# Reordering of TensorE work in the token mixers: attention values and weight transposes against the last input block, and an earlier retention end state

A Trainium2 kernel in raw Bass, reviewed for correctness before it was run.

## The reference

~~~python
import math
import jax, jax.numpy as jnp
from jax import lax
import numpy as np
D_MODEL = 1024
BATCH = 1
SEQ = 128
DEPTH = 2
DEC_BATCH = 1
DEC_SEQ = 128
PAST_LEN = 128
GRID_W = 64
EPS = 1e-6
MIN_GATE = 1e-30
ROPE_BASE = 10000.0
Q_BLOCK = 128
H_DA = 8
DA_QK = 32
DA_V = 64
H_RET = 4
RET_DK = 64
RET_DV = 64
RET_CHUNK = 64
H_HG = 4
HG_DK = 64
HG_DV = 64
HG_CHUNK = 16
D_DA_QK = H_DA * 2 * DA_QK
D_DA_V = H_DA * DA_V
D_RET_QK = H_RET * RET_DK
D_RET_V = H_RET * RET_DV
D_HG_K = H_HG * HG_DK
D_HG_V = H_HG * HG_DV
IN_SPLITS = (D_DA_QK, D_DA_QK, D_DA_V,
             D_RET_QK, D_RET_QK, D_RET_V, D_RET_V,
             D_HG_K, D_HG_K, D_HG_K, D_HG_V, D_HG_V)
D_IN = 2 * D_DA_QK + D_DA_V + 2 * D_RET_QK + 2 * D_RET_V + 3 * D_HG_K + 2 * D_HG_V
D_MIX = D_DA_V + D_RET_V + D_HG_V
N_EXPERTS = 16
N_GROUPS = 4
EXPERTS_PER_GROUP = 4
TOP_K = 2
D_EXPERT = 512
MASKED_SCORE = -2.0
kernel_name = "hybrid_diffusion_prefix_step"
def rmsnorm(x, w):
    xf = x.astype(jnp.float32)
    y = xf * lax.rsqrt(jnp.mean(xf * xf, axis=-1, keepdims=True) + EPS)
    return (y * w.astype(jnp.float32)).astype(x.dtype)
def _split_columns(h):
    parts, start = [], 0
    for size in IN_SPLITS:
        parts.append(h[..., start:start + size])
        start += size
    return parts
def rope_tables(n_tokens):
    rows = n_tokens // GRID_W
    pos_r = jnp.repeat(jnp.arange(rows, dtype=jnp.float32), GRID_W)
    pos_c = jnp.tile(jnp.arange(GRID_W, dtype=jnp.float32), rows)
    n_freq = DA_QK // 4
    inv = ROPE_BASE ** (-jnp.arange(n_freq, dtype=jnp.float32) / n_freq)
    ang = jnp.concatenate([pos_r[:, None] * inv, pos_c[:, None] * inv], axis=-1)
    return jnp.cos(ang), jnp.sin(ang)
def apply_rope(x, cos, sin):
    xp = x.reshape(*x.shape[:-1], DA_QK // 2, 2)
    x1, x2 = xp[..., 0], xp[..., 1]
    c = cos[None, :, None, None, :].astype(x.dtype)
    s = sin[None, :, None, None, :].astype(x.dtype)
    return jnp.stack([x1 * c - x2 * s, x1 * s + x2 * c], axis=-1).reshape(x.shape)
def diff_attention(q, k, v, lam):
    B, Lq = q.shape[0], q.shape[1]
    nb = Lq // Q_BLOCK
    qb = q.reshape(B, nb, Q_BLOCK, *q.shape[2:]).swapaxes(0, 1)
    scale = DA_QK ** -0.5
    def block(qblk):
        s = jnp.einsum('bqhrd,bkhrd->brhqk', qblk, k, preferred_element_type=jnp.float32) * scale
        p = jax.nn.softmax(s, axis=-1)
        w = (p[:, 0] - lam * p[:, 1]).astype(v.dtype)
        return jnp.einsum('bhqk,bkhd->bqhd', w, v)
    out = lax.map(block, qb)
    return out.swapaxes(0, 1).reshape(B, Lq, *v.shape[2:])
def chunk_recurrence(q, k, v, log_a, s0, chunk):
    f32 = jnp.float32
    B, H, L, _ = q.shape
    n = L // chunk
    rs = lambda t: t.astype(f32).reshape(B, H, n, chunk, t.shape[-1])
    q, k, v, la = rs(q), rs(k), rs(v), rs(log_a)
    b = jnp.cumsum(la, axis=-2)
    b_end = b[..., -1:, :]
    mask = jnp.tril(jnp.ones((chunk, chunk), dtype=bool))[:, :, None]
    diff = b[..., :, None, :] - b[..., None, :, :]
    decay = jnp.where(mask, jnp.exp(jnp.minimum(diff, 0.0)), 0.0)
    if la.shape[-1] == 1:
        scores = jnp.einsum('bhncd,bhnsd->bhncs', q, k) * decay[..., 0]
    else:
        scores = jnp.einsum('bhncd,bhnsd,bhncsd->bhncs', q, k, decay)
    o_intra = jnp.einsum('bhncs,bhnse->bhnce', scores, v)
    kv = jnp.einsum('bhncd,bhnce->bhnde', k * jnp.exp(b_end - b), v)
    a_chunk = jnp.exp(b_end[..., 0, :])
    def step(S, inp):
        a_c, kv_c = inp
        return a_c[..., :, None] * S + kv_c, S
    s_fin, s_prev = lax.scan(step, s0.astype(f32),
                             (jnp.moveaxis(a_chunk, 2, 0), jnp.moveaxis(kv, 2, 0)))
    s_prev = jnp.moveaxis(s_prev, 0, 2)
    o_inter = jnp.einsum('bhncd,bhnde->bhnce', q * jnp.exp(b), s_prev)
    return (o_intra + o_inter).reshape(B, H, L, v.shape[-1]), s_fin
def bidir_recurrence(q, k_f, k_b, v, la_f, la_b, s0_f, s0_b, chunk):
    flip = lambda t: jnp.flip(t, axis=2)
    o_f, s_f = chunk_recurrence(q, k_f, v, la_f, s0_f, chunk)
    o_b, s_b = chunk_recurrence(flip(q), flip(k_b), flip(v), flip(la_b), s0_b, chunk)
    return o_f + flip(o_b), s_f, s_b
def token_mixers(hn, l, p, ctx):
    f32 = jnp.float32
    B, L, _ = hn.shape
    proj = jnp.einsum('bld,de->ble', hn, p['w_in'][l])
    (da_q, da_k, da_v, r_q, r_k, r_v, r_g, g_q, g_ff, g_fb, g_i, g_g) = _split_columns(proj)
    lam_init = 0.8 - 0.6 * math.exp(-0.3 * l)
    lp = p['da_lambda'][l].astype(f32)
    lam = jnp.exp(jnp.sum(lp[0] * lp[1])) - jnp.exp(jnp.sum(lp[2] * lp[3])) + lam_init
    q = rmsnorm(da_q.reshape(B, L, H_DA, 2, DA_QK), p['da_qnorm'][l])
    k = rmsnorm(da_k.reshape(B, L, H_DA, 2, DA_QK), p['da_knorm'][l])
    v = da_v.reshape(B, L, H_DA, DA_V)
    if ctx is None:
        o_da = diff_attention(q, k, v, lam)
        s_ret0 = jnp.zeros((B, 2, H_RET, RET_DK, RET_DV), f32)
        s_hg0 = jnp.zeros((B, 2, H_HG, HG_DK, HG_DV), f32)
    else:
        ctx_k, ctx_v, s_ret0, s_hg0 = ctx
        cos, sin = rope_tables(L)
        q = apply_rope(q, cos, sin)
        k_lat = apply_rope(k, cos, sin)
        o_da = diff_attention(q, jnp.concatenate([k_lat, ctx_k.astype(k_lat.dtype)], axis=1),
                              jnp.concatenate([v, ctx_v.astype(v.dtype)], axis=1), lam)
    o_da = rmsnorm(o_da, p['da_subln'][l]) * (1.0 - lam_init)
    to_heads = lambda t, h, d: t.reshape(B, L, h, d).transpose(0, 2, 1, 3)
    rq = to_heads(r_q, H_RET, RET_DK)
    rk = to_heads(r_k, H_RET, RET_DK) * (RET_DK ** -0.5)
    rv = to_heads(r_v, H_RET, RET_DV)
    log_gamma = -jnp.exp(p['ret_decay'][l].astype(f32))
    la = lambda g: jnp.broadcast_to(g[None, :, None, None], (B, H_RET, L, 1))
    o_ret, sr_f, sr_b = bidir_recurrence(rq, rk, rk, rv, la(log_gamma[0]), la(log_gamma[1]),
                                         s_ret0[:, 0], s_ret0[:, 1], RET_CHUNK)
    o_ret = o_ret.transpose(0, 2, 1, 3).astype(hn.dtype)
    o_ret = rmsnorm(o_ret, p['ret_norm'][l]) * jax.nn.silu(r_g.reshape(B, L, H_RET, RET_DV))
    p_lb = jax.nn.softmax(p['hg_lb'].astype(f32), axis=0)
    lb = (jnp.cumsum(p_lb, axis=0) - p_lb[0])[l].reshape(H_HG, 1, HG_DK)
    hq = to_heads(jax.nn.silu(g_q), H_HG, HG_DK)
    zf = to_heads(g_ff, H_HG, HG_DK).astype(f32)
    zb = to_heads(g_fb, H_HG, HG_DK).astype(f32)
    log_f = lambda z: jnp.log(jnp.maximum(lb + (1.0 - lb) * jax.nn.sigmoid(z), MIN_GATE))
    one_minus_f = lambda z: (1.0 - lb) * jax.nn.sigmoid(-z)
    hv = to_heads(g_i, H_HG, HG_DV)
    o_hg, sh_f, sh_b = bidir_recurrence(hq, one_minus_f(zf), one_minus_f(zb), hv, log_f(zf), log_f(zb),
                                        s_hg0[:, 0], s_hg0[:, 1], HG_CHUNK)
    o_hg = o_hg.transpose(0, 2, 1, 3).astype(hn.dtype)
    o_hg = rmsnorm(o_hg, p['hg_norm'][l]) * jax.nn.silu(g_g.reshape(B, L, H_HG, HG_DV))
    mixed = jnp.concatenate([o_da.reshape(B, L, D_DA_V), o_ret.reshape(B, L, D_RET_V),
                             o_hg.reshape(B, L, D_HG_V)], axis=-1)
    out = jnp.einsum('blm,md->bld', mixed, p['w_out'][l])
    if ctx is None:
        return out, (k, v, jnp.stack([sr_f, sr_b], axis=1), jnp.stack([sh_f, sh_b], axis=1))
    return out, None
def moe(h, l, p):
    f32 = jnp.float32
    B, L, _ = h.shape
    scores = jax.nn.sigmoid(jnp.einsum('bld,de->ble', h, p['w_router'], preferred_element_type=f32))
    sel = scores + p['router_bias'].astype(f32)
    group_score = jnp.sum(lax.top_k(sel.reshape(B, L, N_GROUPS, EXPERTS_PER_GROUP), TOP_K)[0], axis=-1)
    best_group = jnp.argmax(group_score, axis=-1)
    in_group = best_group[..., None] == jnp.arange(N_GROUPS)
    masked = jnp.where(jnp.repeat(in_group, EXPERTS_PER_GROUP, axis=-1), sel, MASKED_SCORE)
    _, idx = lax.top_k(masked, TOP_K)
    w = jnp.take_along_axis(scores, idx, axis=-1)
    w = w / jnp.sum(w, axis=-1, keepdims=True)
    gate = jnp.sum(jax.nn.one_hot(idx, N_EXPERTS, dtype=f32) * w[..., None], axis=-2)
    hg = jnp.einsum('bld,edf->blef', h, p['w_gate'][l])
    hu = jnp.einsum('bld,edf->blef', h, p['w_up'][l])
    act = jax.nn.silu(hg) * hu
    return jnp.einsum('blef,ble,efd->bld', act, gate.astype(act.dtype), p['w_down'][l])
def layer(x, cond, l, p, ctx):
    mod = jnp.einsum('...d,de->...e', jax.nn.silu(cond), p['w_ada'][l]) + p['b_ada'][l]
    mod = mod.reshape(-1, 1, 6 * D_MODEL)
    sh1, sc1, g1, sh2, sc2, g2 = jnp.split(mod, 6, axis=-1)
    hn = rmsnorm(x, p['norm_mix'][l]) * (1.0 + sc1) + sh1
    mix, ctx_tensors = token_mixers(hn, l, p, ctx)
    x = x + g1 * mix
    hn = rmsnorm(x, p['norm_ffn'][l]) * (1.0 + sc2) + sh2
    x = x + g2 * moe(hn, l, p)
    return x, ctx_tensors
def setup_inputs(seed: int = 0) -> dict:
    key = jax.random.key(seed)
    ks = jax.random.split(key, 32)
    nrm = lambda k, shape, s=1.0: s * jax.random.normal(k, shape, jnp.float32)
    ret_base = -(5.0 + jnp.arange(H_RET, dtype=jnp.float32)) * math.log(2.0)
    return {
        "x_prompt": nrm(ks[0], (BATCH, SEQ, D_MODEL)),
        "x_sample": nrm(ks[1], (DEC_BATCH, DEC_SEQ, D_MODEL)),
        "cache_k": nrm(ks[2], (DEC_BATCH, DEPTH, PAST_LEN, H_DA, 2, DA_QK)),
        "cache_v": nrm(ks[3], (DEC_BATCH, DEPTH, PAST_LEN, H_DA, DA_V)),
        "state_ret": nrm(ks[4], (DEC_BATCH, DEPTH, 2, H_RET, RET_DK, RET_DV), 0.5),
        "state_hgrn": nrm(ks[5], (DEC_BATCH, DEPTH, 2, H_HG, HG_DK, HG_DV), 0.5),
        "c": nrm(ks[6], (DEC_BATCH, D_MODEL)),
        "c_ctx": nrm(ks[7], (D_MODEL,)),
        "w_in": nrm(ks[8], (DEPTH, D_MODEL, D_IN), D_MODEL ** -0.5),
        "w_out": nrm(ks[9], (DEPTH, D_MIX, D_MODEL), D_MIX ** -0.5),
        "w_ada": nrm(ks[10], (DEPTH, D_MODEL, 6 * D_MODEL), 0.5 * D_MODEL ** -0.5),
        "b_ada": nrm(ks[11], (DEPTH, 6 * D_MODEL), 0.01),
        "norm_mix": 1.0 + nrm(ks[12], (DEPTH, D_MODEL), 0.01),
        "norm_ffn": 1.0 + nrm(ks[13], (DEPTH, D_MODEL), 0.01),
        "da_qnorm": 1.0 + nrm(ks[14], (DEPTH, DA_QK), 0.01),
        "da_knorm": 1.0 + nrm(ks[15], (DEPTH, DA_QK), 0.01),
        "da_lambda": nrm(ks[16], (DEPTH, 4, DA_QK), 0.1),
        "da_subln": 1.0 + nrm(ks[17], (DEPTH, DA_V), 0.01),
        "ret_decay": ret_base + nrm(ks[18], (DEPTH, 2, H_RET), 0.1),
        "ret_norm": 1.0 + nrm(ks[19], (DEPTH, RET_DV), 0.01),
        "hg_lb": nrm(ks[20], (DEPTH, D_HG_K), 0.1),
        "hg_norm": 1.0 + nrm(ks[21], (DEPTH, HG_DV), 0.01),
        "w_router": nrm(ks[22], (D_MODEL, N_EXPERTS), D_MODEL ** -0.5),
        "router_bias": nrm(ks[23], (N_EXPERTS,), 0.01),
        "w_gate": nrm(ks[24], (DEPTH, N_EXPERTS, D_MODEL, D_EXPERT), D_MODEL ** -0.5),
        "w_up": nrm(ks[25], (DEPTH, N_EXPERTS, D_MODEL, D_EXPERT), D_MODEL ** -0.5),
        "w_down": nrm(ks[26], (DEPTH, N_EXPERTS, D_EXPERT, D_MODEL), D_EXPERT ** -0.5),
    }
def reference(x_prompt, x_sample, cache_k, cache_v, state_ret, state_hgrn, c, c_ctx,
              w_in, w_out, w_ada, b_ada, norm_mix, norm_ffn, da_qnorm, da_knorm, da_lambda,
              da_subln, ret_decay, ret_norm, hg_lb, hg_norm, w_router, router_bias,
              w_gate, w_up, w_down):
    p = dict(w_in=w_in, w_out=w_out, w_ada=w_ada, b_ada=b_ada, norm_mix=norm_mix,
             norm_ffn=norm_ffn, da_qnorm=da_qnorm, da_knorm=da_knorm, da_lambda=da_lambda,
             da_subln=da_subln, ret_decay=ret_decay, ret_norm=ret_norm, hg_lb=hg_lb,
             hg_norm=hg_norm, w_router=w_router, router_bias=router_bias,
             w_gate=w_gate, w_up=w_up, w_down=w_down)
    x = x_prompt
    ks_, vs_, srs_, shs_ = [], [], [], []
    for l in range(DEPTH):
        x, (k_l, v_l, sr_l, sh_l) = layer(x, c_ctx, l, p, None)
        ks_.append(k_l)
        vs_.append(v_l)
        srs_.append(sr_l)
        shs_.append(sh_l)
    y_prompt = x
    new_cache_k = jnp.stack(ks_, axis=1)
    new_cache_v = jnp.stack(vs_, axis=1)
    new_state_ret = jnp.stack(srs_, axis=1)
    new_state_hgrn = jnp.stack(shs_, axis=1)
    x = x_sample
    for l in range(DEPTH):
        x, _ = layer(x, c, l, p, (cache_k[:, l], cache_v[:, l], state_ret[:, l], state_hgrn[:, l]))
    y_sample = x
    return (y_prompt, y_sample, new_cache_k, new_cache_v, new_state_ret, new_state_hgrn)
_drawn_inputs = setup_inputs
def setup_inputs(seed=0):
    import zlib
    import numpy as np
    out = dict(_drawn_inputs(seed))
    spreads = {}
    factors = {'state_hgrn': 4.72,
     'norm_mix': 2.701,
     'da_qnorm': 4.52,
     'da_knorm': 14.134,
     'da_subln': 32.592,
     'ret_norm': 31.296,
     'hg_norm': 26.56,
     'cache_k': 8.0,
     'norm_ffn': 4.935,
     'router_bias': 3.422}
    for name, (base, spread) in spreads.items():
        noise = np.random.default_rng([zlib.crc32(name.encode()), seed]).standard_normal(out[name].shape)
        drawn = base * np.exp(spread * noise) if base else spread * noise
        out[name] = __import__('jax').numpy.asarray(drawn.astype(out[name].dtype))
    for name, factor in factors.items():
        out[name] = (out[name] * factor).astype(out[name].dtype)
    return out
~~~

## The kernel before

This version passed the check below.

Parts that the change does not touch are left out, as marked.

~~~python
import itertools
import math
from contextlib import ExitStack
import numpy as np
import concourse.bass as bass
from concourse import mybir
from concourse.alu_op_type import AluOpType as ALU
P = 128
D = 1024
KC = D // P
L = 2
NG = 2
D_IN = 3840
NH, DQ, DV = 8, 32, 64
HR, DR = 4, 64
NE, DE = 16, 512
KE = DE // P
SLOTS = 64
EPS = 1e-6
NLV = 7
N_ROW = 392
RING = 8
N_SLOTS = 13
HOME = {"eP": 8, "wT": 9, "qc": 10, "ra": 11, "kd": 12}
TURN_ORDER = ((10, 2, 3, 4, 5, 11, 12, 6, 7, 0, 1),
              (10, 4, 5, 6, 7, 11, 12, 0, 1, 2, 3))
KEPT = ("e0", "kc", "es", "wT", "e1", "hn", "xy", "fa")
TURN_LOADS = 12
KEPT_AT = 3
KH = KC // 2
BLK = 512
FAR = 1024.0
IN_BLOCKS = (("f", 2816, 512), ("q", 2560, 256), ("a", 0, 512), ("b", 512, 512),
             ("i", 3328, 512), ("r", 1536, 512), ("v", 1024, 512), ("s", 2048, 512))
IN_AT = {name: sum(n for _, _, n in IN_BLOCKS[:i]) for i, (name, _, _) in enumerate(IN_BLOCKS)}
ADA_BEHIND = ((2, 3, 3, 3, 3, 2, 4, 4), (0, 0, 3, 3, 3, 2, 0, 0))
AT_CHANGE = 5
FIRST_SLOT = (0, 2)
T_Q, T_K, T_V, T_RV, T_RG, T_GI, T_GG = 0, 512, 1024, 1536, 1792, 2048, 2304
T_OF = {"a": T_Q, "b": T_K, "v": T_V, "s": T_RV, "i": T_GI}
N_TOK = 2560
LN_LOW = 2.0 ** -60
GRID_W = 64
def host_constants():
# ... lines 45 to 62 left out
    ang = np.concatenate([np.repeat(np.arange(rows), GRID_W)[:, None] * inv, np.tile(np.arange(GRID_W), rows)[:, None] * inv], -1)
# ... lines 64 to 67 left out
    c["over"] = np.tile(np.array([[-1.0] + [float(i * SLOTS) for i in range(1, NG * P // SLOTS)]]), (P, 1))
    c["slot"] = np.tile(np.arange(SLOTS)[None], (P, 1))
    c["token"] = np.tile(np.arange(NG * P)[None] - FAR, (P, 1))
    c["rank4"] = np.tile(np.arange(4, 0, -1)[None], (P, 1))
    c["rank16"] = np.tile(np.arange(NE, 0, -1)[None], (P, 1))
    li = [0.8 - 0.6 * math.exp(-0.3 * l) for l in range(L)]
    c["lami"] = np.tile(np.array([[a, 1.0 - a] for a in li]).reshape(1, -1), (P, 1))
# ... lines 75 to 102 left out
TURNS = NE // 2
SECTIONS = [f"{w}{l}" for l in range(L) for w in "LTA"] + ["end"]
# ... lines 105 to 153 left out
def build(nc, io, known, final=False):
    f32 = mybir.dt.float32
    AF = mybir.ActivationFunctionType
    AX = mybir.AxisListType.X
# ... lines 158 to 161 left out
    with ExitStack() as ctx:
        sems = {}
        def S(name):
            if name not in sems:
                sems[name] = ctx.enter_context(nc.semaphore(name))
            return sems[name]
        def sb(name, *shape):
            return ctx.enter_context(nc.sbuf_tensor(name, [P, *shape], f32))
        ps = ctx.enter_context(nc.psum_tensor("ps", [P, 8, BLK], f32))
# ... lines 171 to 177 left out
        C = {}
# ... lines 179 to 213 left out
        X, Y = xy[:, 0], xy[:, 1]
        fa = sb("fa", 2 * HR * NG * P)
        F = fa[:, 0:HR * NG * P].rearrange("p (h t) -> p h t", h=HR)
        A = fa[:, HR * NG * P:2 * HR * NG * P].rearrange("p (g h t) -> p g h t", g=NG, h=HR)
# ... lines 218 to 230 left out
        roundsi = ctx.enter_context(nc.sbuf_tensor("roundsi", [P, L + 1], mybir.dt.int32))
        blocksi = ctx.enter_context(nc.sbuf_tensor("blocksi", [P, L + 1], mybir.dt.int32))
        rowno = [ctx.enter_context(nc.sbuf_tensor(f"rowno{i}", [P, 1], mybir.dt.int32)) for i in range(2)]
# ... lines 234 to 278 left out
        ADA = {"x": (0, 1), "g": (2, 5), "y": (3, 4)}
        EARLY = [(0, "x", k) for k in range(KC)]
        IN_CHANGE = [(1, "g", k) for k in range(AT_CHANGE)]
        LATER = [[(0, "g", k) for k in range(KC)] + [(0, "y", k) for k in range(KC)] + [(1, "x", k) for k in range(KC)],
# ... lines 283 to 377 left out
        def _(pe):
# ... lines 379 to 463 left out
            for l in range(L):
# ... lines 465 to 541 left out
                    for k in range(KC):
                        col = 256 * a + P * hp
                        last = mm(ps[:, b, 256 * hp:256 * (hp + 1)], ring[:, ss[k // KH], k % KH, col:col + P], hnT[:, k, :], start=(k == 0), stop=(k == KC - 1))
                        if not (hp and k == KC - 1):
                            pay(last)
                    if hp:
                        last.then_inc(c.fills(b, "projP", "r", a), 1)
                        if a:
                            owed.extend(ss)
                    return b
                def by_token(name, g, half, ss, b=None):
                    b = next_bank() if b is None else b
                    for k in range(KH):
                        last = mm(ps[:, b, :], hnT[:, KH * half + k, tok(g)], ring[:, ss[half], k, :], start=(half == 0 and k == 0), stop=(half == 1 and k == KH - 1))
                        if not (half and k == KH - 1):
                            pay(last)
                    if half:
                        last.then_inc(c.fills(b, "projP", name, g), 1)
                    if g:
                        owed.append(ss[half])
                    return b
                def diagonal(g):
                    pe.wait_ge(c.of("hq"), c.at("hq"))
                    b = 4 + 2 * g
                    pe.wait_ge(S(f"bank{b}_free"), c.claim(b))
                    for h in range(HR):
                        last = mm(ps[:, b, h * P:(h + 1) * P], X[:, h, tok(g)], Y[:, h, tok(g)], start=True, stop=True)
                    last.then_inc(c.fills(b, "hD", g), 1)
                def level(g, lv):
                    b = 4 + 2 * g
                    for r in range(2):
                        pe.wait_ge(S(f"bank{b + r}_free"), c.claim(b + r))
                    pe.wait_ge(c.of("hX", g, lv), c.at("hX", g, lv))
                    pe.wait_ge(c.of("hY", g, lv), c.at("hY", g, lv))
                    for h in range(HR):
                        for r, (keys, queries) in enumerate(((X, Y), (Y, X))):
                            q = slice(64 * r, 64 * r + 64)
                            to = ps[:, b + r, 64 * h:64 * (h + 1)].rearrange("p (n b) -> p n b", b=1 << lv)
                            moving = half_blocks(queries[q, h:h + 1, tok(g)], lv, 1 - r).rearrange("p o n b -> p (o n) b")
                            last = mm(to, keys[q, h, tok(g)], moving, start=True, stop=True)
                            if h == HR - 1:
                                last.then_inc(c.fills(b + r, "hS", g, lv, r), 1)
                            else:
                                pay(last)
                def hg_values(g):
                    pe.wait_ge(c.of("projS", "i", g), c.at("projS", "i", g))
                    if g:
                        pe.wait_ge(c.of("hM", g), c.at("hM", g))
                    b = next_bank()
                    pe.wait_ge(c.of("hA", g, NLV - 1), c.at("hA", g, NLV - 1))
                    for h in range(HR):
                        to = ps[:, b, h * DR:(h + 1) * DR]
                        last = mm(to, A[:, g, h, :], proj[:, g, T_GI + h * DR:T_GI + (h + 1) * DR], start=True, stop=not g)
                        if g:
                            last = mm(to, F[:, h, tok(g)], s0h[:, h, :], start=False, stop=True)
                    last.then_inc(c.fills(b, "ho", g), 1)
                def hg_keys():
                    pe.wait_ge(c.of("hM", 0), c.at("hM", 0))
                    bank_of_transposes(("hkd",), [F[:, h, tok(0)] for h in range(HR)], next(turn_of_banks))
                def end_state(i, name, vals):
                    b = 2
                    pe.wait_ge(S(f"bank{b}_free"), c.claim(b))
                    pe.wait_ge(c.of(name + "kdS"), c.at(name + "kdS"))
                    for h in range(HR):
                        last = mm(ps[:, b, h * DR:(h + 1) * DR], kd[:, i, h, :], proj[:, 0, vals + h * DR:vals + (h + 1) * DR], start=True, stop=True)
                    last.then_inc(c.fills(b, name + "state"), 1)
                def da_transposes(g):
                    pe.wait_ge(c.of("qkn", g), c.at("qkn", g))
                    bank_of_transposes(("daqT", g), [proj[:, g, T_Q + m * P:T_Q + (m + 1) * P] for m in range(4)], next(turn_of_banks))
                    bank_of_transposes(("dakT", g), [proj[:, g, T_K + m * P:T_K + (m + 1) * P] for m in range(4)], next(turn_of_banks))
                def da_scores(g, p):
                    nk, nm = 1 + g, 4 // (1 + g)
                    for j in range(4):
                        pe.wait_ge(S(f"bank{4 + j}_free"), c.claim(4 + j))
                    pe.wait_ge(c.of("qT", g), c.at("qT", g))
                    pe.wait_ge(c.of("kT", g), c.at("kT", g))
                    if g:
                        pe.wait_ge(c.of("kTc", g), c.at("kTc", g))
                    for mi in range(nm):
                        m = p * nm + mi
                        for j in range(4):
                            q = slice(DQ * j, DQ * (j + 1))
                            keys = cT[q, m].rearrange("p a t -> p (a t)") if g else kTs[q, m]
                            last = mm(ps[:, 4 + j, mi * nk * P:(mi + 1) * nk * P], qT[q, g, m, :], keys, start=True, stop=True)
                            if mi == nm - 1:
                                last.then_inc(c.fills(4 + j, "score", g, p, j), 1)
                def da_weights(g, p):
                    s, n = eslot(g, p), (1 + g) * P
                    pe.wait_ge(c.of("wP", g, p), c.at("wP", g, p))
                    for i in range(2):
                        srcs = [eP[:, s, 2 * hd * n + i * P:2 * hd * n + (i + 1) * P] if g else eP[:, s, 2 * (4 * i + hd) * n:(2 * (4 * i + hd) + 1) * n] for hd in range(4)]
                        bank_of_transposes(("wPT", g, p, i), srcs, next(turn_of_banks))
                def da_values(g, p):
                    s, n = eslot(g, p), 8 // (1 + g)
                    pe.wait_ge(c.of("projS", "v", g), c.at("projS", "v", g))
                    b = next_bank()
                    for i in range(2):
                        if c.of("wT", g, p, i) is not S(f"bank{b}_free"):
                            pe.wait_ge(c.of("wT", g, p, i), c.at("wT", g, p, i))
                    for hd in range(n):
                        h = n * p + hd
                        for part in range(1 + g):
                            val = ctxv[:, h * DV:(h + 1) * DV] if part else proj[:, g, T_V + h * DV:T_V + (h + 1) * DV]
                            last = mm(ps[:, b, hd * DV:(hd + 1) * DV], wT[:, s, part * BLK + hd * P:part * BLK + (hd + 1) * P], val, start=(part == 0), stop=(part == g))
                    last.then_inc(c.fills(b, "dao", g, p), 1)
                def ret_scores(g):
                    for hl in range(2):
                        pe.wait_ge(S(f"bank{4 + 2 * g + hl}_free"), c.claim(4 + 2 * g + hl))
                    pe.wait_ge(c.of("projS", "r", 0), c.at("projS", "r", 0))
                    pe.wait_ge(c.of("projS", "r", 1), c.at("projS", "r", 1))
                    for hp in range(2):
                        for hl in range(2):
                            q = slice(64 * hl, 64 * hl + 64)
                            last = mm(ps[:, 4 + 2 * g + hl, hp * P:(hp + 1) * P], rkT[q, hp, tok(g)], rqT[q, hp, tok(g)], start=True, stop=True)
                            if hp:
                                last.then_inc(c.fills(4 + 2 * g + hl, "rS", g, hl), 1)
                def ret_values(g):
                    pe.wait_ge(c.of("projS", "s", g), c.at("projS", "s", g))
                    if g:
                        pe.wait_ge(c.of("rqi", g), c.at("rqi", g))
                    b = next_bank()
                    pe.wait_ge(c.of("rA", g), c.at("rA", g))
                    for h in range(HR):
                        to = ps[:, b, h * DR:(h + 1) * DR]
                        last = mm(to, rA[:, g, h, :], proj[:, g, T_RV + h * DR:T_RV + (h + 1) * DR], start=True, stop=not g)
                        if g:
                            for d in range(2):
                                last = mm(to, rqi[:, d, h // 2, :], s0r[:, d, h, :], start=False, stop=(d == 1))
                    last.then_inc(c.fills(b, "ro", g), 1)
                blocks = {}
                def open_block(name):
                    blocks[name] = [slot(RING), slot(RING + 1)] if name == "f" else [slot(), slot()]
                    return blocks[name]
                def ada_behind(name):
                    ada_steps(ADA_BEHIND[l]["fqabirvs".index(name)])
                b = next_bank()
                if not l:
                    stream_zeros(b, 5)
                ss = open_block("f")
                by_head_and_group("f", 0, ss, b)
                by_head("f", 1, ss)
                ada_behind("f")
                ss = open_block("q")
                queries_by_head_pair(ss)
                ada_behind("q")
                ss = open_block("a")
                b = by_token("a", 0, 0, ss)
                by_token("a", 0, 1, ss, b)
                b = by_token("a", 1, 0, ss)
                diagonal(0)
                diagonal(1)
                by_token("a", 1, 1, ss, b)
                ada_behind("a")
                ss = open_block("b")
                for g in range(NG):
                    b = by_token("b", g, 0, ss)
                    level(0, 2 * g)
                    level(1, 2 * g)
                    by_token("b", g, 1, ss, b)
                    level(0, 2 * g + 1)
                    level(1, 2 * g + 1)
                ada_behind("b")
                ss = open_block("i")
                b = by_token("i", 0, 0, ss)
                level(0, 4)
                level(1, 4)
                by_token("i", 0, 1, ss, b)
                level(0, 5)
                level(1, 5)
                b = by_token("i", 1, 0, ss)
                level(0, 6)
                level(1, 6)
                by_token("i", 1, 1, ss, b)
                ada_behind("i")
                da_transposes(0)
                if not l:
                    pe.wait_ge(c.of("later_dma"), c.at("later_dma"))
                pe.wait_ge(c.of("params"), c.at("params"))
                ss = open_block("r")
                b = by_head_pair(0, 0, ss)
                da_scores(0, 0)
                by_head_pair(0, 1, ss, b)
                hg_values(0)
                b = by_head_pair(1, 0, ss)
                da_transposes(1)
                by_head_pair(1, 1, ss, b)
                ada_behind("r")
                hg_values(1)
                bank_of_transposes(("ctxkT", 1), [ctxk[:, m * P:(m + 1) * P] for m in range(4)], next(turn_of_banks))
                ss = open_block("v")
                b = by_token("v", 0, 0, ss)
                da_scores(1, 0)
                by_token("v", 0, 1, ss, b)
                hg_keys()
                da_weights(0, 0)
                b = by_token("v", 1, 0, ss)
                da_scores(1, 1)
                by_token("v", 1, 1, ss, b)
                da_weights(1, 0)
                ada_behind("v")
                da_values(0, 0)
                ss = open_block("s")
                b = by_token("s", 0, 0, ss)
                ret_scores(0)
                ret_scores(1)
                da_values(1, 0)
                by_token("s", 0, 1, ss, b)
                modulation_by_feature(l, 1, next(turn_of_banks))
                da_weights(1, 1)
                bank_of_transposes(("rkd",), [rkT[:, hp, tok(0)] for hp in range(2)], next(turn_of_banks))
                b = by_token("s", 1, 0, ss)
                ret_values(0)
                by_token("s", 1, 1, ss, b)
                ada_behind("s")
                da_values(1, 1)
                ret_values(1)
                transposed("mix", "mixed", 0, (6, 7))
                ada_steps(len(LATER[l]))
                def out_of(n, g):
                    ss = out_slots[n // 2]
                    b = 4 + 2 * (n % 2) + g
                    pe.wait_ge(S(f"bank{b}_free"), c.claim(b))
                    last = sweep(ps[:, b, 0:256], lambda k: hnT[:, k, tok(g)], lambda k: by_k(ss[k // KH], BLK)[:, k % KH, 256 * (n % 2):256 * (n % 2 + 1)], KC)
                    last.then_inc(c.fills(b, "out", n, g), 1)
                    if g and n % 2:
                        owed.extend(ss)
                out_slots = [[slot(), slot()]]
                copied_group("mix", 0)
                out_of(0, 0)
                out_of(1, 0)
                transposed("mix", "mixed", 1)
                end_state(0, "r", T_RV)
                out_slots.append([slot(), slot()])
                out_of(2, 0)
                out_of(3, 0)
                copied_group("mix", 1)
                out_of(0, 1)
                out_of(1, 1)
                normalized_group("hn2", "xn2", 0)
                end_state(1, "h", T_GI)
                out_of(2, 1)
                out_of(3, 1)
                def scores(g):
                    copied_group("hn2", g)
                    return sweep(ps[:, 2, g * NE:(g + 1) * NE], lambda k: hnT[:, k, tok(g)], lambda k: wrt[:, k, :], KC)
                pe.wait_ge(S("bank2_free"), c.claim(2))
                scores(0)
                normalized_group("hn2", "xn2", 1, lambda b: stream_zeros(b, 9))
                for b in range(4, 8):
                    pe.wait_ge(S(f"bank{b}_free"), c.claim(b))
                    mm(ps[:, b, :], zeros[:, 0:P], zeros[:, 0:BLK], start=True, stop=False, skip_group_check=True)
                scores(1).then_inc(c.fills(2, "router"), 1)
                def row_bank(g, h):
                    bank_of_transposes(("rows", g, h), [hnT[:, 4 * h + k, g * P:(g + 1) * P] for k in range(4)])
                for h in range(2):
                    for g in range(NG):
                        row_bank(g, h)
                if l + 1 < L:
                    modulation_by_feature(l + 1, 0, 3)
                pe.wait_ge(S("bank2_free"), c.claim(2))
                stream_zeros(2, 9 if l else 7)
                pe.wait_ge(c.of("picks", 0), c.at("picks", 0))
                picked = rt[:, 13]
                mm(ps[:, 2, 0:NG * NE], step_pattern(1, 1), picked.rearrange("p g e -> p (g e)"), start=True, stop=False, skip_group_check=True)
                mm(ps[:, 2, NE:2 * NE], C["ones"][:], picked[:, 0], start=False, stop=True, skip_group_check=True).then_inc(c.fills(2, "ahead"), 1)
                pe.wait_ge(S("bank1_free"), c.claim(1))
                for g in range(NG):
                    last = mm(ps[:, 1, 0:NE], C["ones"][:], picked[:, g], start=(g == 0), stop=(g == 1))
                last.then_inc(c.fills(1, "counts"), 1)
                for g in range(NG):
                    for h in range(2):
                        pe.wait_ge(c.of("rowsS", g, h), c.at("rowsS", g, h))
                pe.wait_ge(S("bank0_free"), c.claim(0))
                mm(ps[:, 0, :], zeros[:, 0:P], zeros[:, 0:BLK], start=True, stop=True).then_inc(c.fills(0, "idle"), 1)
                mm(ps[:, 0, :], zeros[:, 0:P], zeros[:, 0:BLK], start=True, stop=True).then_inc(S("bank0_free"), 1)
                until = pe.alloc_register(f"rounds_until{l}")
                with pe.Fori(c.cum[l], until) as r:
                    c.t = r
                    led.where = f"T{l}"
                    led.found[((led.where, 0), "seat", 0)] = ("seat", led.where, 0)
                    def gather():
                        led.turn = 0
                        pe.wait_ge(c.of("seat", 0), c.at("seat", 0))
                        for half in range(2):
                            pe.wait_ge(S(f"bank{half}_free"), c.claim(half))
                            for k in range(KH):
                                for g in range(NG):
                                    last = mm(ps[:, half, k * P:(k + 1) * P], rows[:, g, KH * half + k, :], seat[:, g, :], start=(g == 0), stop=(g == 1))
                                    if not (k == KH - 1 and g):
                                        pay(last)
                            last.then_inc(c.fills(half, "xT", half), 1)
                    def scatter(t, h):
                        led.turn = t
                        pe.wait_ge(c.of("seatTs"), c.at("seatTs"))
                        pe.wait_ge(c.of("ys", h), c.at("ys", h))
                        for g in range(NG):
                            pay(mm(ps[:, 4 + 2 * g + h, :], seatT[t % 3][:, g, :], ys[:, h, :], start=False, stop=False, skip_group_check=True))
                    def turn_slot(t, at):
                        if at != KEPT_AT:
                            return slot(TURN_ORDER[l][at if at < KEPT_AT else at - 1])
                        pe.wait_ge(S(f"{KEPT[t]}_kept"), 16 * (l + 1))
                        return KEPT[t]
                    def gathered_half(t, half):
                        led.turn = t
                        pe.wait_ge(c.of("gathered"), c.at("gathered"))
                        bank_of_transposes(("xT", half), [gathered_rows[t % 2][:, KH * half + k, :] for k in range(KH)], half)
                    def seats_turned(t, b, at=0):
                        led.turn = t
                        pe.wait_ge(c.of("seatG", 0), c.at("seatG", 0))
                        bank_of_transposes(("seatT",), [seatG[:, g, :] for g in range(NG)], b)
                    def gates_to_all(g):
                        for h in range(2):
                            pe.wait_ge(S(f"bank{h}_free"), c.claim(h))
                        for h in range(2):
                            strip = slice(32 * (2 + h), 32 * (2 + h) + 32)
                            row = 32 * (2 + h) + g
                            for part_ in range(2):
                                sl = slice(256 * part_, 256 * (part_ + 1))
                                last = mm(ps[:, h, sl], C["ident"][strip, row:row + 1].broadcast_to([32, P]), modG[strip, sl], start=True, stop=True)
                                if not part_:
                                    pay(last)
                            last.then_inc(c.fills(h, "gate2P", g, h), 1)
                    pe.wait_ge(c.of("bias"), c.at("bias"))
                    gather()
                    for t in range(TURNS):
                        led.turn = t
                        for i in range(2):
                            pe.wait_ge(S(f"bank{2 + i}_free"), c.claim(2 + i))
                            for half in range(2):
                                if not t and not i and half:
                                    led.turn = 1
                                    pe.wait_ge(c.of("seatG", 0), c.at("seatG", 0))
                                    bank_of_transposes(("seatT",), [a[:, g, :] for a in (seatG, picked_token) for g in range(NG)], 1)
                                    led.turn = t
                                pair = [turn_slot(t, 4 * i + 2 * half + e) for e in range(2)]
                                pe.wait_ge(c.of("xTs", half), c.at("xTs", half))
                                for k in range(KH):
                                    for e, s in enumerate(pair):
                                        last = mm(ps[64 * e:64 * e + 64, 2 + i, :], xT[:, KH * half + k, 64 * e:64 * e + 64], by_k(s, BLK)[:, k, :], start=(half == 0 and k == 0), stop=(half == 1 and k == KH - 1), skip_group_check=True)
                                        if k == KH - 1 and not (half and e):
                                            last.then_inc(S(f"slot{s}_used"), 1)
                                        elif not (half and e and k == KH - 1):
                                            pay(last)
                            owed.append(pair[1])
                            last.then_inc(c.fills(2 + i, "gu", i), 1)
                        if t:
                            scatter(t - 1, 0)
                        led.turn = t
                        pe.wait_ge(c.of("act"), c.at("act"))
                        bank_of_transposes(("actT",), [act[:, k * P:(k + 1) * P] for k in range(KE)], 0)
                        if t:
                            scatter(t - 1, 1)
                        if t + 2 < TURNS:
                            seats_turned(t + 2, 1)
                        led.turn = t
                        pe.wait_ge(c.of("actTs"), c.at("actTs"))
                        for h in range(2):
                            pe.wait_ge(S(f"bank{2 + h}_free"), c.claim(2 + h))
                        for half in range(2):
                            if half and t + 1 < TURNS:
                                for part_ in range(2):
                                    gathered_half(t + 1, part_)
                                led.turn = t
                            elif half:
                                gates_to_all(0)
                            pair = [turn_slot(t, 8 + 2 * half + e) for e in range(2)]
                            rows_of = [place(s).rearrange("p (k n) -> p k n", k=KE // 2) for s in pair]
                            for h in range(2):
                                for k in range(KE // 2):
                                    for e, s in enumerate(pair):
                                        kk = KE // 2 * half + k
                                        last = mm(ps[64 * e:64 * e + 64, 2 + h, :], actT[:, kk, 64 * e:64 * e + 64], rows_of[e][:, k, h * BLK:(h + 1) * BLK], start=(kk == 0), stop=(kk == KE - 1), skip_group_check=True)
                                        if h and k == KE // 2 - 1 and not (half and e):
                                            last.then_inc(S(f"slot{s}_used"), 1)
                                        elif not (half and e and k == KE // 2 - 1):
                                            pay(last)
                                if half:
                                    last.then_inc(c.fills(2 + h, "yP", h), 1)
                            if half:
                                owed.append(pair[1])
                    gates_to_all(1)
                    pe.wait_ge(S("rounds"), l + 2)
                    pe.reg_load(until, roundsi[0:1, one(l + 1)])
                    pe.wait_ge(c.of("seatTs"), c.at("seatTs"))
                    for g in range(NG):
                        for h in range(2):
                            pe.wait_ge(c.of("ys", h), c.at("ys", h))
                            last = mm(ps[:, 4 + 2 * g + h, :], seatT[t % 3][:, g, :], ys[:, h, :], start=False, stop=True, skip_group_check=True)
                            last.then_inc(c.makes(f"round_sums{2 * g + h}", 0), 1)
                c.cum[l + 1] = count_of_rounds(pe, l + 1)
                led.where = f"A{l}"
                for b in range(4, 8):
                    pe.sem_inc(c.fills(b, "y", b - 4), 1)
            assert not owed
        @block.vector
        def _(dve):
            c = Counts(led, S)
            led.where = "start"
            tt, ts, stt = v.tensor_tensor, v.tensor_scalar, v.scalar_tensor_tensor
            step = ["dve_step"]
            def st(ins, *label):
                ins.then_inc(c.makes(*(label or (step[0],))), 1)
                dve.wait_ge(S(c.last[0]), c.last_value())
            def red(out, in_, op=ALU.add):
                return v.tensor_reduce(out=out, in_=in_, axis=AX, op=op)
            def cols(a, g, n, h=HR):
                return proj[:, g, a:a + n].rearrange("p (h d) -> p h d", h=h)
            st(v.memset(epsc[:], EPS))
            st(v.memset(roundsf[:], 0.0))
            st(v.tensor_copy(roundsi[:], roundsf[:]), "rounds")
            st(v.tensor_copy(blocksi[:], roundsf[:]), "blocks")
            st(v.memset(silT[:].rearrange("p k n -> p (k n)"), 0.0))
            st(v.memset(zero[:], 0.0))
            st(v.memset(s0r[:].rearrange("p r h e -> p (r h e)"), 0.0), "s0r_zero")
            led.found[("start", "eps",)] = ("dve_step", "start", 1)
            dve.wait_ge(c.of("cond_dma"), c.at("cond_dma"))
            dve.wait_ge(c.of("sile"), c.at("sile"))
            st(ts(t1[:, 0:16], sile[:].rearrange("p g k -> p (g k)"), 1.0, None, ALU.add))
            st(v.reciprocal(t1[:, 16:32], t1[:, 0:16]))
            st(tt(silT[:, :, 0:NG].rearrange("p k g -> p g k"), condT[:], t1[:, 16:32].rearrange("p (g k) -> p g k", k=KC), ALU.mult), "silT", 0)
            led.found[(led.where, "silT")] = led.found[(led.where, "silT", 0)]
            for l in range(L):
                c.l = l
                led.where = f"L{l}"
                modT = modTs[:, l]
                def normed(stage, g):
                    dve.wait_ge(c.of(stage + "r", g), c.at(stage + "r", g))
                    for h in range(2):
                        half = slice(h * BLK, (h + 1) * BLK)
                        st(ts(xs[:, g, half], x[:, g, half], stat[:, g, 2:3], None, ALU.mult), stage, g, h)
                def modulation_by_feature(l, norm):
                    dve.wait_ge(c.of("modT", l, norm), c.at("modT", l, norm))
# ... lines 974 to 1051 left out
                def gates(p):
                    E, R = e2[:, p], F[:, 2 * p:2 * p + 2, :].rearrange("p h t -> p (h t)")
# ... lines 1054 to 1069 left out
                def queries():
                    E = e2[:, 0]
# ... lines 1072 to 1424 left out
        def _(acte):
# ... lines 1426 to 1452 left out
            for l in range(L):
# ... lines 1454 to 1565 left out
                def weights(g, p):
                    s = eslot(g, p)
                    for i in range(2):
                        evac(("wPT", g, p, i), wT[:, s, i * BLK:(i + 1) * BLK], "wT", g, p, i)
                def end_state(i, name):
                    evac((name + "state",), None, name + "stateS", fn=lambda src: nc.scalar.copy(stout[:, i].rearrange("p h e -> p (h e)"), src[:, 0:256]))
                def store_state(i, out, name="stored"):
# ... lines 1573 to 1621 left out
                mixed_columns(1)
                end_state(0, "r")
                store_state(0, "o_ret")
                squares_in_parts(0)
                end_state(1, "h")
                squares_in_parts(1)
                shifted("hn2", 1)
# ... lines 1629 to 1776 left out
_INS = ["x_prompt", "x_sample", "w_in", "w_out", "w_ada", "b_ada", "w_experts"]
# ... lines 1778 to 1806 left out
_OUTS = [("o_yp", (1, P, D)), ("o_ys", (1, P, D)), ("o_k", (1, L, P, NH, 2, DQ)), ("o_v", (1, L, P, NH, DV)),
         ("o_ret", (1, L, 2, HR, DR, DR)), ("o_hg", (1, L, 2, HR, DR, DR))]
def kernel(**inputs):
# ... lines 1810 to 1815 left out
    consts["rbias"] = np.tile(np.asarray(inputs["router_bias"]).reshape(1, NE), (P, 1))
# ... lines 1817 to 1820 left out
    for nth in range(3):
        nc = bacc.Bacc("TRN2", target_bir_lowering=False, num_devices=1, dynamic_dma_scratch_size=2048)
        dram = {n: nc.dram_tensor(n, a.shape, mybir.dt.from_np(a.dtype), kind="ExternalInput").ap() for n, a in arrays.items()}
        outs = {n: nc.dram_tensor("out_" + n, shape, mybir.dt.float32, kind="ExternalOutput").ap() for n, shape in _OUTS}
        aps = {n: dram["in_" + n] for n in names}
        aps.update(outs)
        for l in range(L):
            aps[f"token_rows{l}"] = nc.dram_tensor(f"token_rows{l}", (NG * P, D), mybir.dt.float32, kind="Internal").ap()
        aps["gates"] = nc.dram_tensor("gates", (L, NG, D), mybir.dt.float32, kind="Internal").ap()
# ... lines 1830 to 1834 left out
~~~

## The change

The change moves dependent TensorE work later, behind independent projection matmuls, so that the engine does not stall on softmax weights that VectorE and ScalarE are still preparing. The first value product now follows the first half of block "s", and the last weight transposes run between the two halves of that block's second group. The retention end state moves ahead of the wait for the copied mixed columns, to fill that gap. The arithmetic is unchanged; only the order of issue and the PSUM banks taken in turn differ.

~~~diff
--- before.py
+++ after.py
@@ -738,19 +738,19 @@
                 da_scores(1, 1)
                 by_token("v", 1, 1, ss, b)
                 da_weights(1, 0)
                 ada_behind("v")
-                da_values(0, 0)
                 ss = open_block("s")
                 b = by_token("s", 0, 0, ss)
+                da_values(0, 0)
                 ret_scores(0)
                 ret_scores(1)
                 da_values(1, 0)
                 by_token("s", 0, 1, ss, b)
                 modulation_by_feature(l, 1, next(turn_of_banks))
-                da_weights(1, 1)
                 bank_of_transposes(("rkd",), [rkT[:, hp, tok(0)] for hp in range(2)], next(turn_of_banks))
                 b = by_token("s", 1, 0, ss)
+                da_weights(1, 1)
                 ret_values(0)
                 by_token("s", 1, 1, ss, b)
                 ada_behind("s")
                 da_values(1, 1)
@@ -765,13 +765,13 @@
                     last.then_inc(c.fills(b, "out", n, g), 1)
                     if g and n % 2:
                         owed.extend(ss)
                 out_slots = [[slot(), slot()]]
+                end_state(0, "r", T_RV)
                 copied_group("mix", 0)
                 out_of(0, 0)
                 out_of(1, 0)
                 transposed("mix", "mixed", 1)
-                end_state(0, "r", T_RV)
                 out_slots.append([slot(), slot()])
                 out_of(2, 0)
                 out_of(3, 0)
                 copied_group("mix", 1)
~~~

## The check

The check is the build for the chip, then a run in the instruction-level simulator with its race detector on. The run must end, and the outputs must be finite and agree with the reference within bounds. The ways it can end:

A. it passes
B. a data race: two accesses to the same memory (SBUF, PSUM or DRAM) that nothing orders, a PSUM bank conflict among them
C. a semaphore race: a wait that different increments can meet, or an increment or clear that is not ordered with a wait and can change what the wait sees
D. deadlock or hang: instructions wait on each other for ever, whether the build finds the cycle, the simulator stops, or the run times out
E. NaN or inf turns up in an output or on the way
F. wrong values: finite, but they differ from the reference by more than the check allows
G. a read of memory that was never written or still holds another tile's data, or an access out of bounds
H. the build refuses the kernel: no space, an operand or instruction that the hardware rules do not allow, or a check of the builder such as low-precision accumulation
I. the chip stops the program with an error

## The review, before the run

Only TensorE's program moves. VectorE and ScalarE keep their order, so the risks are bank reuse and the order in which those engines free banks.

**Operands, found safe**
- `da_values(0, 0)` still waits for `wT` and for `projS v 0`. It still precedes `da_weights(1, 1)`, so a reused `wT` slot is read before ScalarE can overwrite it.
- `da_weights(1, 1)` still waits for `wP`, and `da_values(1, 1)` still follows it.
- `end_state(0, "r", T_RV)` waits for `rkdS`. The `proj` columns it reads were already awaited by `ret_values(0)` through `projS s 0`.
- No weight slot changes its order of use, because the `slot()` and `open_block` calls keep their sequence.
- Shapes, start and stop flags, and numerics inside each helper are unchanged.

**End state in bank 2**
- ScalarE evacuates it after `mixed_columns(1)`, and TensorE now fills it before `transposed("mix", "mixed", 1)`.
- This is safe if that transpose does not default to bank 2. The default is not shown; banks 0 and 1 are likely.
- The next visible claim of bank 2 is `end_state(1, "h", ...)`, which ScalarE also serves later.

**How many banks turn**
- Banks 4 to 7 belong to `diagonal`, `level`, `da_scores` and `ret_scores`.
- The ada steps come in groups of eight, spread over blocks: 2+3+3, 3+3+2, 4+4. The gate code reads `modG` in four 32-partition strips of 512 columns. That points to one full PSUM bank kept open across blocks.
- This leaves three of banks 0 to 3 for `turn_of_banks`, with bank 3 the likely ada bank. The old code never takes more than two turning banks inside an open projection; `da_transposes(1)` inside `by_head_pair(1, ...)` is the worst case.

**Walk before, three banks from j**
- dao00 takes j, s0 takes j+1, dao10 takes j+2.
- The modulation takes j, and the two wPT banks take j+1 and j+2.
- rkd takes j, s1 takes j+1, ro0 takes j+2.
- s1 closes before its bank comes round again.

**Walk after**
- s0 takes j, dao00 takes j+1, dao10 takes j+2. The second half of s0 then closes j, which is fine.
- The modulation takes j, rkd takes j+1, and s1 opens j+2.
- With s1 open, `da_weights(1, 1)` takes j and j+1.
- `ret_values(0)` then calls `next_bank()` and gets j+2, the bank still held by s1.
- The second half, `by_token("s", 1, 1, ss, b)`, comes after `ret_values(0)`. It alone signals the fill of s1 that would let the consumer free the bank.

If `claim` counts claims, TensorE waits for a free that depends on its own later instruction, which is a deadlock. If it counts fills, the wait passes. `ret_values(0)` then opens a group with `start=True` inside s1's open sum. The consumer of `ro` reads the bank while the second half writes it, which gives a race, a group-check refusal or wrong sums. By the Trainium skill's PSUM page, such a start clears the written bits of the whole bank on the quadrants it writes, so s1's partial sum would be lost.

**A second blocking order**
- The second wPT bank is rkd's bank, so its claim needs rkd evacuated.
- If ScalarE evacuates rkd after `weights(1, 1)`, it waits for wPT(1,1,1) while TensorE waits for rkd. VectorE may be the evacuator instead; that code is not shown.

With four turning banks the walk closes: s1, two transposes and ro0 occupy four distinct banks, and the version should pass.

The least trusted place is `ret_values(0)` issued with s1 open, after the newly inserted `da_weights(1, 1)`.

A 0.27, B 0.15, C 0.02, D 0.42, E 0.01, F 0.05, G 0.02, H 0.05, I 0.01

Forecast: D

## The result

The version deadlocked.

~~~text
DeadlockException: Deadlock detected!
simulate(): machine quiescent with 7 timeline(s) still parked — deadlock:
  core 0 I-1408: parked on SemWait { wait: SyncWait { sync_type: semaphore, id: 149, ant_name: Some("bank2_free"), wait_mode: sem_ge_imm, wait_value: Some(12), wait_reg: None }, receive_overhead_ns: 12 }
  core 0 I-171: parked on SemWait { wait: SyncWait { sync_type: semaphore, id: 101, ant_name: Some("slot1_used"), wait_mode: sem_ge_imm, wait_value: Some(7), wait_reg: None }, receive_overhead_ns: 0 }
  core 0 I-5417: parked on SemWait { wait: SyncWait { sync_type: semaphore, id: 226, ant_name: Some("sq_ro"), wait_mode: sem_ge_imm, wait_value: Some(1), wait_reg: None }, receive_overhead_ns: 7 }
  core 0 I-5419: parked on DeviceAcquire { device: Engine { engine: DVE, component: WAIT_STAGE }, role: OTHER, parts: DeviceParts { mask: 65535, mode: 0 } }
  core 0 I-7676: parked on SemWait { wait: SyncWait { sync_type: semaphore, id: 128, ant_name: Some("bank2_full"), wait_mode: sem_ge_imm, wait_value: Some(11), wait_reg: None }, receive_overhead_ns: 8 }
  core 0 I-7678: parked on DeviceAcquire { device: Engine { engine: Activation, component: WAIT_STAGE }, role: OTHER, parts: DeviceParts { mask: 65535, mode: 0 } }
  core 0 I-8841: parked on SemWait { wait: SyncWait { sync_type: semaphore, id: 147, ant_name: Some("bank0_free"), wait_mode: sem_ge_imm, wait_value: Some(20), wait_reg: None }, receive_overhead_ns: 8 }
  Core 0: PE waits for ACT, ACT waits for PE.
  The program has branches, so an instruction said to be still to come may never run.
  Core 0: PE is stuck at I-1408 (EventSemaphore, just before kernel.py:383): bank2_free (Sem149) is 11 and must be >= 12. ACT I-7687 (TensorCopy, kernel.py:1443) would add 1, but comes 7 instructions after I-7676, where ACT is stuck; 53 more instructions would add to it.
  Core 0: ACT is stuck at I-7676 (Activation, kernel.py:1548): bank2_full (Sem128) is 10 and must be >= 11. PE I-1412 (Matmult, kernel.py:383) would add 1, but comes 4 instructions after I-1408, where PE is stuck; 53 more instructions would add to it.
  Core 0: SP is stuck at I-171 (DMACopy, kernel.py:306): slot1_used (Sem101) is 6 and must be >= 7. PE I-1418 (Matmult, kernel.py:383) would add 1, but comes 9 instructions after I-1408, where PE is stuck; 21 more instructions would add to it.
  Core 0: DVE is stuck at I-5417 (TensorReduce, kernel.py:946): sq_ro (Sem226) is 0 and must be >= 1. ACT I-7676 (Activation, kernel.py:1548) would add 1, but ACT is stuck at it; 3 more instructions would add to it.
[cut]
~~~

## The repair

A later version passed the same check. Against the failing version:

~~~diff
--- before.py
+++ after.py
@@ -619,24 +619,24 @@
                         pe.wait_ge(c.of("kTc", g), c.at("kTc", g))
                     for mi in range(nm):
                         m = p * nm + mi
                         for j in range(4):
                             q = slice(DQ * j, DQ * (j + 1))
                             keys = cT[q, m].rearrange("p a t -> p (a t)") if g else kTs[q, m]
                             last = mm(ps[:, 4 + j, mi * nk * P:(mi + 1) * nk * P], qT[q, g, m, :], keys, start=True, stop=True)
                             if mi == nm - 1:
                                 last.then_inc(c.fills(4 + j, "score", g, p, j), 1)
-                def da_weights(g, p):
+                def da_weights(g, p, banks=None):
                     s, n = eslot(g, p), (1 + g) * P
                     pe.wait_ge(c.of("wP", g, p), c.at("wP", g, p))
                     for i in range(2):
                         srcs = [eP[:, s, 2 * hd * n + i * P:2 * hd * n + (i + 1) * P] if g else eP[:, s, 2 * (4 * i + hd) * n:(2 * (4 * i + hd) + 1) * n] for hd in range(4)]
-                        bank_of_transposes(("wPT", g, p, i), srcs, next(turn_of_banks))
+                        bank_of_transposes(("wPT", g, p, i), srcs, banks[i] if banks else next(turn_of_banks))
                 def da_values(g, p):
                     s, n = eslot(g, p), 8 // (1 + g)
                     pe.wait_ge(c.of("projS", "v", g), c.at("projS", "v", g))
                     b = next_bank()
                     for i in range(2):
                         if c.of("wT", g, p, i) is not S(f"bank{b}_free"):
                             pe.wait_ge(c.of("wT", g, p, i), c.at("wT", g, p, i))
                     for hd in range(n):
                         h = n * p + hd
@@ -743,19 +743,19 @@
                 b = by_token("s", 0, 0, ss)
                 da_values(0, 0)
                 ret_scores(0)
                 ret_scores(1)
                 da_values(1, 0)
                 by_token("s", 0, 1, ss, b)
                 modulation_by_feature(l, 1, next(turn_of_banks))
                 bank_of_transposes(("rkd",), [rkT[:, hp, tok(0)] for hp in range(2)], next(turn_of_banks))
                 b = by_token("s", 1, 0, ss)
-                da_weights(1, 1)
+                da_weights(1, 1, (4, 5))
                 ret_values(0)
                 by_token("s", 1, 1, ss, b)
                 ada_behind("s")
                 da_values(1, 1)
                 ret_values(1)
                 transposed("mix", "mixed", 0, (6, 7))
                 ada_steps(len(LATER[l]))
                 def out_of(n, g):
                     ss = out_slots[n // 2]
~~~

## Which parts matter

Each of these was run through the same check:

- only the part of the repair at lines 628 to 628 (from `def da_weights(g, p):`) of the failing version: deadlocked, as before
- the repair without its part at lines 633 to 633 (from `bank_of_transposes(("wPT", g, p, i), srcs, next(turn_of_banks))`) of the failing version: deadlocked, as before
- the repair without its part at lines 752 to 752 (from `da_weights(1, 1)`) of the failing version: deadlocked, as before

## Why

The fault is `da_weights(1, 1)` in its new place between the two halves of block "s", group 1, while it still takes two banks from `turn_of_banks`.

**Where TensorE stands.** ScalarE's I-7676 waits for `bank2_full` >= 11 and would itself raise `sq_ro`, so it reads the retention output. `sq_ro` is still 0, so this is the first one: group 0 of layer 0.

TensorE's I-1412 would make that eleventh fill, four instructions after I-1408. `ret_values(0)` has exactly four matmuls, one per head with `g` zero, and the last carries the fill. I-1408 is therefore the claim inside its `b = next_bank()`, and the bank given is 2.

**Code order on TensorE.**
1. `b = by_token("s", 1, 0, ss)` claims a bank and starts its sum. It does not signal, because `c.fills` is reached only under `if half:`.
2. `da_weights(1, 1)` takes two turns, one per `next(turn_of_banks)`.
3. `ret_values(0)` takes the third turn.
4. `by_token("s", 1, 1, ss, b)` finishes the sum and signals it.

Before the change, no turn lay between steps 1 and 3. With three turning banks, two extra turns bring step 3 round to the bank opened in step 1.

The counts fit if a claim counts claims and the free semaphore begins at 1. The open block's claim needed 11, which is met. Ten fills have happened. The next claim needs 12, so one more free must come.

**The cycle.** The waiter is `ret_values(0)` at I-1408. With three turning banks the holder is the open block, whose fill in step 4 comes later in the same instruction stream.

ScalarE's next free of bank 2, I-7687, lies behind I-7676. I-7676 waits for the fill that `ret_values(0)` would make. VectorE waits on `sq_ro`. SP waits on `slot1_used`, which TensorE pays after I-1408. These two are consequences.

**The repair.** It sends the two weight transposes to banks 4 and 5: `banks[i] if banks else next(turn_of_banks)`, called as `da_weights(1, 1, (4, 5))`. Again no turn lies between opening the block and `ret_values(0)`.

Both banks were last filled by `ret_scores(0)`. `ret_values(0)` waits for `rA` anyway, and the next printed user of either is `out_of(0, 0)`.

This is a cure: the circular wait is gone, and no wait was weakened.

The runs of parts agree. The new signature alone still deadlocks, since nobody passes banks. Leaving out the use of `banks[i]`, or the argument at the call, also deadlocks. The signature is needed only so that the call is legal and `banks` is defined where it is read.

The later `da_values(0, 0)` and the earlier `end_state(0, "r", T_RV)` remain in the passing version, so the two of them together do not cause the failure.

**Not settled.** The cycle of `turn_of_banks` and the body of `claim` are not printed. With four turning banks, the same walk would give `ret_values(0)` the bank of `rkd`. That would block too if ScalarE frees it only after I-7676. The plain TensorCopy at I-7687 suits a copy of the "s" sum better. Either way the two extra turns are the cause, and the same repair removes them.

## On a chip

It should hang on a chip as well: the waits of TensorE and ScalarE are semaphore waits in the engines' own instruction streams, and by the tool's report each needs an instruction that lies behind the other. The Trainium skill's page "Debugging Trainium Hangs" lists an unsatisfiable set of semaphore waits as a cause of kernel hangs; no chip run is shown.

## The review in hindsight

The review forecast D and named the place. The deciding step was the bank walk after the change: "`ret_values(0)` then calls `next_bank()` and gets j+2, the bank still held by s1." It joined this to the fact that the second half "alone signals the fill of s1". The tool's stop at a bank claim four instructions before the retention fill matches this.

One step is incomplete. For four turning banks the review says the walk "closes" because "s1, two transposes and ro0 occupy four distinct banks, and the version should pass." It checked only that these four differ from one another. Counting one turn further back, ro0 would take the bank of `rkd`, so its claim would need `rkd` evacuated first. The review had raised that very dependence for the three-bank case, in "A second blocking order", and did not carry it over.

That second order is not where the run stopped. It would have held TensorE inside `da_weights(1, 1)`, whereas TensorE reached `ret_values(0)`.

## What to carry to other kernels

When work that takes PSUM banks from a rotation is moved, count the turns between the instruction that opens an accumulation and the one that signals it, before and after the move. If the turns taken inside the open span bring the rotation back to the open bank, TensorE waits for a free that depends on its own later instruction, or, where a claim does not count the open block, would write into the open sum. Count also who last filled the bank that each later claim receives, and what the engine that frees it is waiting for at that point. Giving the moved work fixed banks outside the rotation restores the old spacing, as the passing version did here with banks 4 and 5; the earlier and later users of those banks must then be checked as well.
